# A change to a kernel

A Trainium2 kernel in raw Bass. Each change is traced through the code before it is run; then its result is given, and at the end why.

## The inputs

From the reference program:

~~~python
D_MODEL = 1024
BATCH = 1
SEQ = 512
DEPTH = 2
N_A = DEPTH // 2
N_B = DEPTH - N_A
N_VRES = max(N_A - 1, 0)
HEAD_DIM = 64
N_HEADS = D_MODEL // HEAD_DIM
D_FF = 4 * D_MODEL
DECAY_LORA = 64
AAA_LORA = 64
MV_LORA = 32
GATE_LORA = 160
Q_BLOCK = 128
N_MOD = 6
NORM_EPS = 1e-6
GN_EPS = 64e-5
L2_EPS = 1e-12
CTX_LEN = 256
GRID_W = 64
N_MIXERS = 2
EXPAND = 2
D_INNER = EXPAND * D_MODEL
MLSTM_HEADS = 4
MLSTM_HEAD_DIM = D_INNER // MLSTM_HEADS
CHUNK = 64
CONV_K = 3
FOURIER_GROUPS = 8
FOURIER_GROUP_DIM = D_INNER // FOURIER_GROUPS
N_MLSTM_LAYERS = (DEPTH + 1) // 2
N_FOURIER_LAYERS = DEPTH // 2
LAST_MLSTM = ((DEPTH - 1) // N_MIXERS) * N_MIXERS
EPS = 1e-6
H = MLSTM_HEADS
DH = MLSTM_HEAD_DIM
_drawn_inputs = setup_inputs
def setup_inputs(seed=0):
    out = dict(first_inputs(seed))
    for name, value in second_inputs(seed + 1).items():
        if name != "x":
            out[name + "_2"] = value
    return out
def setup_inputs(seed=0):
    import zlib
    import numpy as np
    out = dict(_drawn_inputs(seed))
    spreads = {}
    factors = {'rw_w1': 8.0,
     'rw_w2': 8.0,
     'rw_kk': 3.925,
     'rw_ka': 3.745,
     'rw_lnw': 4.175,
     'rw_lnb': 6.234,
     'kv_norm_g': 8.0,
     'kv_mod_b': 8.0,
     'kv_kg': 8.0,
     'fx_qg': 8.0,
     'm_conv_b_2': 2.97,
     'm_b_i_2': 8.0}
    for name, (base, spread) in spreads.items():
        noise = np.random.default_rng([zlib.crc32(name.encode()), seed]).standard_normal(out[name].shape)
        drawn = base * np.exp(spread * noise) if base else spread * noise
        out[name] = __import__('jax').numpy.asarray(drawn.astype(out[name].dtype))
    for name, factor in factors.items():
        out[name] = (out[name] * factor).astype(out[name].dtype)
    return out
~~~

## The kernel

This version passes the check below. Parts that the changes do not touch are left out, as marked.

~~~python
from contextlib import ExitStack
import numpy as np
import concourse.bass as bass
from concourse import mybir
F32 = mybir.dt.float32
F32R = mybir.dt.float32r
ACT = mybir.ActivationFunctionType
ALU = mybir.AluOpType
AX = mybir.AxisListType
ds = bass.ds
P = 128
T = 512
D = 1024
KT = D // P
TX = 256
TA = TX + T
NF = 4 * D // P
E2 = 2048
ET = E2 // P
# ... lines 20 to 25 stand in the diff
LAGGED = (*(f"{n}{j}" for n in ("kk_squared", "kk_summed", "scale_used", "centred", "bonus_used", "y_summed")
            for j in range(2)), "scale_spread",
          *(f"acc_free{b}" for b in range(NACC)), "mat_by_act", "mat_by_dve", "mid_ready", "qk_sum", "qk_sum",
          "o_gated", "gt_used0", "gt_used1", "gt_used2", "gt_used3")
HALF = 0.6065306597126334
NORM_EPS, GN_EPS = 1e-6, 64e-5
def cols(v):
    return np.ascontiguousarray(np.asarray(v).reshape(-1, P).T)
def blocks(w, width=256, kt=8):
    w = np.asarray(w)
    rows, n = w.shape
    b = w.reshape(rows // (P * kt), kt, P, n // width, width).transpose(3, 0, 2, 1, 4)
    b = b.reshape(-1, P, kt * width)
    out = np.zeros((b.shape[0], P, BLK), w.dtype)
    out[:, :, :kt * width] = b
    return out
# ... lines 42 to 45 left out
def stream(x):
    def mlp(i):
        up, down = x["mlp_up"][i], x["mlp_down"][i]
# ... lines 49 to 84 left out
    for h in range(4):
        c, after = slice(512 * h, 512 * (h + 1)), slice(512 * (h + 1), 512 * (h + 2))
# ... lines 87 to 93 left out
        g[:, :, :12 * P] = gate.reshape(1, P, -1)
        if h < 3:
            seq.append(("split", f"xm{h + 1}", blocks(w_in[:, after])))
        seq += [("split", f"q{h}", blocks(x["m_w_q_2"][0, h], 512, 4)),
                ("split", f"k{h}", blocks(x["m_w_k_2"][0, h], 512, 4)),
                ("raw", f"gate{h}", g)]
    f_in = x["f_w_in_2"][0]
    seq += [("split", "o", blocks(w_in[:, E2:2 * E2])),
# ... lines 102 to 109 stand in the diff
    for i in range(2):
        v[f"nmix{i}"] = cols(x["norm_mix_g"][i])
        v[f"nmlp{i}"] = cols(x["norm_mlp_g"][i])
        v[f"modb{i}"] = cols(x["mod_b"][i])
        v[f"adab{i}"] = cols(x["b_ada_2"][i])
        v[f"n2{i}"] = cols(x["norm_g_2"][i])
    v["c"] = cols(x["c"])
    v["c3"] = np.stack([cols(x["c"]), cols(x["c_2"]), cols(x["c_ctx_2"])], 1).reshape(P, -1)
# ... lines 118 to 136 left out
def constants():
# ... lines 138 to 143 left out
    up, upi = same * (i[:, None] < i[None]), same * (i[:, None] <= i[None])
    c["mrec"] = np.concatenate([up, upi], 1)
    c["m16"] = i[:, None] // 16 == i[None] // 16
    c["mlow16"] = c["m16"] * (i[:, None] > i[None])
    c["keep"] = np.tile(np.arange(T) % CH != 0, (P, 1))
    c["causal"] = np.where(i[None] <= i[:, None], 0.0, -1e30)
    c["fwd"] = (i[:, None] <= i[None]) * 1.0
    c["rev"] = (i[:, None] >= i[None]) * 1.0
    c["epsn"] = np.full((P, 1), NORM_EPS)
# ... lines 153 to 164 stand in the diff
    vec, con = vectors(x), constants()
    ch, tok = dft_tables()
    arrays = {
        "wst": np.concatenate([b for _, _, b in seq]),
        "vec": np.concatenate(list(vec.values()), 1),
        "con": np.concatenate(list(con.values()), 1),
        "xT": np.ascontiguousarray(np.asarray(x["x"])[0].T.reshape(KT, P, T).transpose(1, 0, 2)),
        "cT": np.ascontiguousarray(np.asarray(x["ctx_2"])[0].T.reshape(KT, P, TX).transpose(1, 0, 2)),
# ... lines 173 to 176 left out
    for table, parts in ((vat, vec), (cat, con)):
        at = 0
# ... lines 179 to 188 left out
class Engine:
    def __init__(self, book, name):
        self.book, self.name, self.latest = book, name, None
        self.made, self.took = {}, {}
    def up(self, sem):
        self.made[sem] = self.made.get(sem, 0) + 1
        self.latest = sem
        return sem, 1
    def up16(self, sem):
        self.made[sem] = self.made.get(sem, 0) + 16
        self.latest = sem
        return sem, 16
    def used(self, sem):
        return sem, self.book.base.get(sem, 0) + self.took[sem]
    def skip(self, sem, k):
        self.took[sem] = self.took.get(sem, 0) + k
    def last(self):
        return self.latest, self.book.base.get(self.latest, 0) + self.made[self.latest]
    def need(self, sem, k=1):
        self.took[sem] = self.took.get(sem, 0) + k
        return sem, self.book.base.get(sem, 0) + self.took[sem]
    def again(self, sem):
        n = self.took.get(sem, 0)
# ... lines 212 to 214 left out
        return [(sem, self.book.base.get(sem, 0) + n)]
    def loop(self, e, n, body):
        made, took, latest = dict(self.made), dict(self.took), self.latest
        body(Dry(), 0)
        dm = {s: v - made.get(s, 0) for s, v in self.made.items()}
        dt = {s: v - took.get(s, 0) for s, v in self.took.items()}
        def at(start, step, i):
            return {s: start.get(s, 0) + (i * step[s] if step[s] else 0) for s in step}
        self.latest = latest
        with e.Fori(0, n) as i:
# ... lines 225 to 249 stand in the diff
        ring_at = (nc.sbuf_base + 31) // 32 * 32
        fixed("split_ring", [P, 2 * SPL * BLK])
        whi, wlo = (nc.alloc_sbuf_tensor_at(n, [P, SPL, BLK], F32R, offset=ring_at + 4 * j * SPL * BLK)
                    for j, n in enumerate(("whi", "wlo")))
        scaled = nc.alloc_sbuf_tensor_at("scaled", [P, KT, 256], F32, offset=ring_at)
        csum = nc.alloc_sbuf_tensor_at("csum", [P, COND_TURN, 2, 256], F32, offset=ring_at + 4 * BLK)
        vec = fixed("vec_sb", [P, A["vec"].shape[1]])
        con = fixed("con_sb", [P, A["con"].shape[1]])
# ... lines 258 to 270 left out
        def tiles(name, at, n=None, dt=F32, shape=None):
            shape = shape or [P, n, T]
            words = int(np.prod(shape[1:]))
            assert at * T + words <= NT * T, (name, at, words, NT)
            if name not in named:
                named[name] = nc.alloc_sbuf_tensor_at(name, shape, dt, offset=off0 + at * 2048)
            return named[name]
        ps = ctx.enter_context(nc.psum_tensor("ps", [P, 8, 512], F32))
        def V(name, i=None, n=1):
            at, width = vat[name]
            return vec[:, at:at + width] if i is None else vec[:, at + i:at + i + n]
        def C(name):
            at, width = cat[name]
# ... lines 284 to 286 left out
        seqno, firsts, n_split, n_raw = [], {}, 0, 0
# ... lines 288 to 301 left out
        def settle(e):
            e.nop(nofuse=True)
        def load_weights(sp, upto):
            upto = min(upto, len(raws))
            while sent["dma"] < upto:
                r = sent["dma"]
                if r < RAW:
                    sp.dma_start(wraw[:, r], A["wst"][r]).then_inc(w_full[r], 16)
# ... lines 310 to 330 left out
        def split_weights(pool, upto):
            upto = min(upto, n_split)
            while sent["pool"] < upto:
# ... lines 334 to 340 left out
                def one(k, i):
# ... lines 342 to 347 left out
                    pool.tensor_tensor(wlo[:, s], wraw[:, f], whi[:, s].bitcast(F32),
                                       ALU.subtract).then_inc(w_split, 1)
# ... lines 350 to 366 left out
        acc_ready = sem("acc_ready")
        acc_free = [sem(f"acc_free{b}") for b in range(NACC)]
        turn = {"acc": 0}
        def block_of(e, q, i, xhi, xlo, nk, width, tokens=((0, T),), k0=0, first=True, final=True, m0=0, mn=None,
# ... lines 371 to 376 left out
            for m in range(width // P if mn is None else mn):
                for a, (t0, nt) in enumerate(tokens):
# ... lines 379 to 397 left out
                    if final:
                        o.then_inc(*PE.up(acc_ready))
        def tokens_of(e, q, i, xhi, xlo, nk=8, width=256):
# ... lines 401 to 404 left out
            for t in range(T // P):
# ... lines 406 to 416 left out
                o.then_inc(*PE.up(acc_ready))
# ... lines 418 to 421 left out
        def bank():
            b = turn["evac"] % NACC
            turn["evac"] += 1
            return b
        sq, rms, nt = (tiles(n, 24 + 2 * j, 2) for j, n in enumerate(("sq", "rms", "nt")))
        hh, hl = tiles("hh", 8, KT, F32R), tiles("hl", 16, KT, F32R)
# ... lines 428 to 443 left out
        def norm_dve(e, src, gain, shift=None, n=T, hi=None, lo=None, plain=None):
# ... lines 445 to 455 left out
            def low(k):
                e.wait_ge(*VE.need(sem("rounded")))
                e.scalar_tensor_tensor(lo(k), nt[:, k % 2, :n], shift(k), hi(k).bitcast(F32), ALU.add,
                                       ALU.subtract).then_inc(*VE.up(sem("x_ready")))
            for k in range(KT):
                if k >= 2 and not plain:
                    e.wait_ge(*VE.last())
                to = plain(k) if plain and shift is None else nt[:, k % 2, :n]
# ... lines 464 to 495 left out
        x_sb = tiles("x", 0, KT)
        phase_start()
        with nc.Block() as block:
            @block.sync
            def _(sp):
                sp.dma_start(vec[:], A["vec"]).then_inc(*SP.up16(sem("vec_loaded")))
                sp.dma_start(con[:], A["con"]).then_inc(*SP.up16(sem("con_loaded")))
                sp.dma_start(x_sb[:], A["xT"]).then_inc(*SP.up16(sem("x_loaded")))
                load_weights(sp, ahead("mod0")[0])
                sp.wait_ge(sem("vec_loaded"), 16)
                sp.wait_ge(sem("con_loaded"), 16)
                sp.wait_ge(sem("x_loaded"), 16)
            @block.gpsimd
            def _(pool):
                for k, name in enumerate(LAGGED):
                    pool.memset(started[:, k:k + 1], 0.0).then_inc(*GP.up(sem(name)))
                split_weights(pool, ahead("mod0")[1])
            @block.scalar
            def _(act):
                act.wait_ge(*AC.need(sem("vec_loaded"), 16))
                act.activation(cact[:], V("c"), ACT.Silu).then_inc(*AC.up(sem("cond")))
                act.activation(cact3[:].rearrange("p c k -> p (c k)"), V("c3"),
                               ACT.Silu).then_inc(*AC.up(sem("cond")))
            @block.tensor
            def _(pe):
                pe.wait_ge(*PE.need(sem("cond"), 2))
                cond_blocks(pe, "mod0", cact[:].rearrange("p (k c) -> p k c", c=1), 1, ps[:, 7, :])
            @block.vector
            def _(dve):
                dve.wait_ge(w_cond, firsts["mod0"][1] + 8)
                dve.wait_ge(*VE.need(sem("vec_loaded"), 16))
                dve.tensor_tensor(mod[0][:, :16], ps[:, 7, :16], V("modb0", 0, 16), ALU.add).then_inc(*VE.up(sem("dve")))
# ... lines 528 to 531 left out
            def _(dve):
                dve.memset(hpad[:, :, 0:1], 0.0).then_inc(*VE.up(sem("dve")))
                gains(dve, 0, V("nmix0"), mod[0][:, 8:16])
                norm_dve(dve, lambda k: x_sb[:, k], lambda k: coef[:, 0, k:k + 1], lambda k: mod[0][:, k:k + 1],
                         plain=lambda k: hpad[:, k, 1:])
            @block.scalar
            def _(act):
                norm_act(act, lambda k: x_sb[:, k], 7)
            @block.tensor
            def _(pe):
                norm_pe(pe, 7)
# ... lines 543 to 551 left out
        with nc.Block() as block:
            names = ("wr", "w1", "a1", "wk", "wv", "w2a2", "g1")
            @block.sync
            def _(sp):
                load_weights(sp, ahead(*names)[0])
            @block.gpsimd
            def _(pool):
                split_weights(pool, ahead(*names)[1])
# ... lines 560 to 576 left out
            def _(dve):
                def mixing(j, buf, done):
                    if done:
                        dve.wait_ge(*VE.need(acc_ready, done))
                    for k in range(KT + 1):
                        if k < KT:
                            dve.tensor_tensor(dif[:, k % 2], hpad[:, k, :T], hpad[:, k, 1:],
                                              ALU.subtract).then_inc(*VE.up(sem("dve")))
# ... lines 585 to 587 left out
                        if k:
                            dve.wait_ge(*VE.need(sem("mix_high")))
                            dve.tensor_tensor(buf[1][:, k - 1], mix[:, (k - 1) % 2], buf[0][:, k - 1].bitcast(F32),
                                              ALU.subtract).then_inc(*VE.up(sem("mix_ready")))
                def hidden_low(x, lo, hi):
                    dve.wait_ge(*VE.need(sem("hid_high")))
                    dve.tensor_tensor(lo, x, hi.bitcast(F32), ALU.subtract).then_inc(*VE.up(sem("hid_ready")))
# ... lines 595 to 606 left out
            def _(act):
                def high(buf, tiles_=range(KT)):
                    for k in tiles_:
                        act.wait_ge(*AC.need(sem("mixed")))
                        act.activation(buf[0][:, k], mix[:, k % 2], ACT.Copy).then_inc(*AC.up(sem("mix_high")))
                def read_out(dst, func, bias=0.0, rows=slice(0, P)):
                    b = bank()
                    act.wait_ge(*AC.need(acc_ready))
                    act.activation(dst, ps[rows, b], func, bias=bias).then_inc(*AC.up(acc_free[b]))
                def hidden(x, func, hi, rows=slice(0, P)):
                    read_out(x, func, rows=rows)
                    act.wait_ge(*AC.last())
                    act.activation(hi, x, ACT.Copy).then_inc(*AC.up(sem("hid_high")))
# ... lines 620 to 642 left out
        def work(name, n=1, shape=None):
            at = [next(w) for _ in range(n)]
# ... lines 645 to 679 left out
        with nc.Block() as block:
            @block.sync
            def _(sp):
                load_weights(sp, ahead("ada0c")[0])
# ... lines 684 to 710 left out
            def _(pe):
                n_act, n_dve = WKV_ACT, WKV_DVE
                def turn_of(e, i):
                    ready, last, made = {}, {}, {"a": 0, "v": 0}
                    seen, wanted = {"a": 0, "v": 0}, []
                    def wait_for_wanted():
                        for to, s, tot in (("a", ev_a, n_act), ("v", ev_v, n_dve)):
                            latest = max([n for t, n in wanted if t == to] + [0])
                            if latest > seen[to]:
                                e.wait_ge(s, book.base.get(s, 0) + i * tot + latest)
# ... lines 721 to 988 left out
            def _(dve):
                chain = sem("dve")
                at = vat["pair"][0]
# ... lines 992 to 1144 left out
        def one_of(buf, i):
            return buf[:, ds(i, 1)].rearrange("p a t -> p (a t)")
# ... lines 1147 to 1160 left out
            def _(sp):
                load_weights(sp, ahead(*names)[0])
            @block.gpsimd
            def _(pool):
                split_weights(pool, ahead(*names)[1])
            @block.tensor
            def _(pe):
                block_of(pe, firsts["g2"][1], 0, sgh, sgl, 2, D)
                pe.wait_ge(*PE.need(sem("x_ready"), KT))
                linear(pe, "wo", hh, hl)
            @block.scalar
            def _(act):
                for k in range(KT):
                    act.wait_ge(*AC.need(acc_free[k % NACC]))
                    act.activation(hh[:, k], yg[:, k % 2], ACT.Copy).then_inc(*AC.up(sem("rounded")))
                act.dma_start(x_sb[:], A["xT"]).then_inc(*AC.up16(sem("x_again")))
# ... lines 1177 to 1212 left out
                def _(dve):
                    norm_dve(dve, lambda k: x_sb[:, k], lambda k: coef[:, gain_no, k:k + 1],
                             lambda k: shift[:, k:k + 1], hi=lambda k: hh[:, k], lo=lambda k: hl[:, k])
                @block.scalar
                def _(act):
                    norm_act(act, lambda k: x_sb[:, k], 7, lambda k: shift[:, k:k + 1], hi=lambda k: hh[:, k])
                @block.tensor
                def _(pe):
                    norm_pe(pe, 7)
# ... lines 1222 to 1224 left out
        def mlp_phase(layer):
            order = [("up", 0), ("up", 1), ("down", 0), ("up", 2), ("down", 1), ("up", 3), ("down", 2), ("down", 3)]
# ... lines 1227 to 1230 left out
                def _(sp):
                    load_weights(sp, ahead(*names)[0])
                @block.gpsimd
                def _(pool):
                    split_weights(pool, ahead(*names)[1])
                @block.tensor
                def _(pe):
                    for name, (what, q) in zip(names, order):
                        if what == "up":
                            linear(pe, name, hh, hl)
                        else:
                            pe.wait_ge(*PE.need(sem("mid_ready"), KT))
                            linear(pe, name, midh[q % 2], midl[q % 2])
# ... lines 1244 to 1293 left out
            def _(sp):
                load_weights(sp, ahead(*names)[0])
            @block.gpsimd
            def _(pool):
                split_weights(pool, ahead(*names)[1])
            @block.tensor
            def _(pe):
                linear(pe, "kvk", hh, hl)
                block_of(pe, firsts["kvf"][1], 0, hh, hl, KT, P)
                for j in range(4):
                    tokens_of(pe, firsts["kvv"][1] + j, 0, hh, hl)
# ... lines 1305 to 1343 left out
            def _(sp):
                load_weights(sp, ahead("fq")[0])
            @block.gpsimd
            def _(pool):
                split_weights(pool, ahead("fq")[1])
            @block.tensor
            def _(pe):
                linear(pe, "fq", hh, hl)
# ... lines 1352 to 1407 left out
            def _(dve):
                dve.wait_ge(*VE.need(sem("f_turned")))
                dve.tensor_copy(ftok[:], ps[:, 7, :64].rearrange("p (t h) -> p t h", h=16)).then_inc(*VE.up(sem("dve")))
                dve.wait_ge(*VE.need(sem("qk_rms")))
                dve.reciprocal(qk_rms[:], qk_rms[:]).then_inc(*VE.up(sem("qk_inverse")))
# ... lines 1413 to 1564 left out
            def _(sp):
                load_weights(sp, ahead("fo")[0])
            @block.gpsimd
            def _(pool):
                split_weights(pool, ahead("fo")[1])
            @block.tensor
            def _(pe):
                linear(pe, "fo", oh, ol)
            @block.vector
            def _(dve):
                add_to_x(dve, lambda m: mod[1][:, ds(16 + m, 1)])
# ... lines 1576 to 1581 left out
                def _(dve):
                    norm_dve(dve, lambda k: x[:, k], lambda k: g[:, k:k + 1],
                             plain=lambda k: out_tiles[:, k])
                @block.scalar
                def _(act):
                    norm_act(act, lambda k: x[:, k], 7)
                @block.tensor
                def _(pe):
                    norm_pe(pe, 7)
# ... lines 1591 to 1595 left out
        d_keep = nc.dram_tensor("d_keep", (P, KT, T), F32, kind="Internal").ap()
        for src, gain_no, shift, part, n in ((x_sb, 5, ada0[:, 0, 0:8], LAT, T), (ctx_sb, 6, ada0[:, 1, 0:8],
                                                                                   slice(0, TX), TX)):
            phase_start()
            with nc.Block() as block:
                @block.sync
                def _(sp):
                    if n == TX:
                        sp.dma_start(d_keep, x_sb[:]).then_inc(*SP.up16(sem("x_kept")))
                        sp.wait_ge(*SP.need(sem("x_kept"), 16))
                @block.vector
                def _(dve):
                    norm_dve(dve, lambda k: src[:, k], lambda k: coef[:, gain_no, k:k + 1],
                             lambda k: shift[:, k:k + 1], n=n, hi=lambda k: h2h[:, k, part],
                             lo=lambda k: h2l[:, k, part])
                @block.scalar
                def _(act):
                    norm_act(act, lambda k: src[:, k], 7, lambda k: shift[:, k:k + 1], n=n, hi=lambda k: h2h[:, k, part])
                    if n == T:
                        act.dma_start(ctx_sb[:], A["cT"]).then_inc(*AC.up16(sem("ctx_loaded")))
                        act.wait_ge(*AC.last())
                @block.tensor
                def _(pe):
                    norm_pe(pe, 7, n=n)
# ... lines 1620 to 1625 left out
        rowt = fixed("rowt", [P, NACC])
# ... lines 1627 to 1629 left out
        d_x = nc.dram_tensor("d_x", (4, P, 4, T), F32, kind="Internal").ap()
        d_h = nc.dram_tensor("d_h", (4, P, 4, T), F32, kind="Internal").ap()
        spans = ((0, TX), (TX, T))
        KS = 512 ** -0.5
        order = [("xm", 0, n) for n in range(8)]
# ... lines 1635 to 1639 left out
        with nc.Block() as block:
# ... lines 1641 to 1645 left out
            def _(sp):
                load_weights(sp, ahead(*names)[0])
            @block.gpsimd
            def _(pool):
                split_weights(pool, ahead(*names)[1])
            @block.tensor
            def _(pe):
                made = [0]
                def bank_free():
                    made[0] += 1
                    return [taken(*order[made[0] - 1 - NACC])] if made[0] > NACC else []
                def tile_bank():
                    b = turn["acc"] % NACC
                    turn["acc"] += 1
                    for w in bank_free():
                        pe.wait_ge(*w)
                    return b
# ... lines 1663 to 1666 left out
                for h in range(HM):
# ... lines 1668 to 1670 left out
                    for s in range(6):
# ... lines 1672 to 1674 left out
                        o.then_inc(*PE.up(acc_ready))
# ... lines 1676 to 1690 left out
                    for s in range(6):
# ... lines 1692 to 1695 left out
                        o.then_inc(*PE.up(acc_ready))
            @block.scalar
            def _(act):
                def read_out(dst, n, **kw):
                    b = bank()
                    act.wait_ge(*AC.need(acc_ready))
                    act.activation(dst, ps[:, b, :n], ACT.Copy, **kw).then_inc(*AC.up(acc_taken))
# ... lines 1703 to 1705 left out
                def silu(h, m):
# ... lines 1707 to 1710 left out
                    act.dma_start(d_x[h, :, m], xc[:, m % 2, LAT]).then_inc(*AC.up16(sem(f"skip_sent{m % 2}")))
                    act.activation(xch[:, m], xc[:, m % 2], ACT.Copy).then_inc(*AC.up(sem("xc_high")))
                for m in range(4):
                    xm_tile(0, m)
                for h in range(HM):
# ... lines 1716 to 1724 left out
                    act.dma_start(d_v[h], ssb[:]).then_inc(*AC.up16(sem("v_sent")))
# ... lines 1726 to 1733 left out
                    act.dma_start(d_s[h], ssb[:]).then_inc(*AC.up16(sem("s_sent")))
# ... lines 1735 to 1738 left out
            def _(dve):
# ... lines 1740 to 1762 left out
                def low(m):
                    dve.wait_ge(*VE.need(sem("xc_high")))
                    dve.tensor_tensor(xcl[:, m], xc[:, m % 2], xch[:, m].bitcast(F32),
                                      ALU.subtract).then_inc(*VE.up(sem("xc_ready")))
                    dve.wait_ge(*VE.last())
                for h in range(HM):
# ... lines 1769 to 1773 left out
                    dve.wait_ge(w_cond, firsts[f"gate{h}"][1] + 1)
# ... lines 1775 to 1789 left out
            def _(act):
                act.wait_ge(*AC.need(sem("gz_ready")))
                act.activation(gl[:], gz[:], ACT.Abs).then_inc(*AC.up(sem("gl")))
                act.wait_ge(*AC.last())
                act.activation(gl[:], gl[:], ACT.Exp, scale=-1.0).then_inc(*AC.up(sem("gl")))
                act.wait_ge(*AC.last())
                act.activation(gl[:], gl[:], ACT.Ln, bias=1.0).then_inc(*AC.up(sem("gl")))
# ... lines 1797 to 1825 left out
            def _(pe):
                pe.wait_ge(*PE.need(sem("gate_rows"), 4))
                for d in range(2):
                    for s in range(6):
                        o = pe.transpose(ps[:, 7, 24 * d + 4 * s:24 * d + 4 * s + 4], gnat[:, d, P * s:P * s + P],
                                         ident[:4, :4])
                o.then_inc(*PE.up(sem("g_turned")))
# ... lines 1833 to 1845 left out
        with nc.Block() as block:
            @block.sync
            def _(sp):
                for i in range(HM):
                    if i:
                        sp.wait_ge(*SP.need(sem("sw_ready"), len(parts)))
                    sp.dma_start(sld[:], d_s[i]).then_inc(*SP.up16(sem("s_in")))
                    for m in range(4):
                        if i:
                            sp.wait_ge(*SP.need(sem("h_done")))
                        sp.dma_start(vld[:, :, P * m:P * m + P],
                                     d_v[i, :, :, P * m:P * m + P]).then_inc(*SP.up16(sem(f"v_in{m}")))
# ... lines 1858 to 1912 left out
            def _(act):
                def spread_taken(n):
                    act.wait_ge(*AC.need(sem("spread")))
                    if n < 2:
                        act.activation(mb[:, n], ps[:, 6 + n], ACT.Copy).then_inc(*AC.up(sem("spread_taken")))
# ... lines 1918 to 1928 left out
                def result(i, m):
# ... lines 1930 to 1932 left out
                    act.activation(hb[i % 2][:, m], ps[:, m], ACT.Copy).then_inc(*AC.up(sem("h_taken")))
                def send(i):
                    act.wait_ge(*AC.need(sem("h_normed")))
                    act.dma_start(d_h[i], hb[i % 2][:]).then_inc(*AC.up16(sem("h_sent")))
# ... lines 1937 to 2034 left out
        y_sb = tiles("y_sb", 32, 16)
        skip_sb = tiles("skip_sb", 48, 16)
        yh, yl = tiles("yh", 48, 16, F32R), tiles("yl", 32, 16, F32R)
        gt_, yz = tiles("gt_", 64, 4), tiles("yz", 68, 4)
        def gated(e, func, free=None):
            for j in range(4):
                b = bank()
                for w in free(j) if free else ():
                    e.wait_ge(*w)
                e.wait_ge(*AC.need(acc_ready))
# ... lines 2045 to 2062 stand in the diff
            @block.tensor
            def _(pe):
                linear(pe, "o", h2h, h2l, tokens=((TX, T),))
            @block.scalar
            def _(act):
                AC.loop(act, 4, lambda e, i: gated(e, ACT.Sigmoid, lambda j: AC.again(sem(f"gt_used{j}"))))
# ... lines 2069 to 2076 stand in the diff
                        e.wait_ge(*VE.need(acc_free[j]))
                        e.tensor_tensor(y, y, gt_[:, j], ALU.mult).then_inc(*VE.up(sem(f"gt_used{j}")))
                        e.wait_ge(*VE.last())
                        e.scalar_tensor_tensor(y, one_of(skip_sb, 4 * i + j), vec[:, ds(vat["skip"][0] + 4 * i + j, 1)],
                                               y, ALU.mult, ALU.add).then_inc(*VE.up(sem("dve")))
                VE.loop(dve, 4, four)
        def silu_phase(name, xhi, xlo, **kw):
            phase_start()
            with nc.Block() as block:
                @block.sync
                def _(sp):
                    load_weights(sp, ahead(name)[0])
                @block.gpsimd
                def _(pool):
                    split_weights(pool, ahead(name)[1])
                @block.tensor
                def _(pe):
                    linear(pe, name, xhi, xlo, **kw)
                @block.scalar
                def _(act):
                    def four(e, i):
                        gated(e, ACT.Silu)
                        for j in range(4):
                            e.wait_ge(*AC.need(sem(f"gated{j}")))
                            settle(e)
                            e.activation(one_of(yh, 4 * i + j), yz[:, j], ACT.Copy).then_inc(*AC.up(sem("y_high")))
                    AC.loop(act, 4, four)
                @block.vector
                def _(dve):
                    def four(e, i):
# ... lines 2107 to 2110 left out
                        for j in range(4):
                            e.wait_ge(*VE.need(sem("y_high")))
                            e.tensor_tensor(one_of(yl, 4 * i + j), yz[:, j], one_of(yh, 4 * i + j).bitcast(F32),
                                            ALU.subtract).then_inc(*VE.up(sem("dve")))
                        e.wait_ge(*VE.last())
                    VE.loop(dve, 4, four)
        def wide_out(name, gate):
            phase_start()
            with nc.Block() as block:
                @block.sync
                def _(sp):
                    load_weights(sp, ahead(name)[0])
                @block.gpsimd
                def _(pool):
                    split_weights(pool, ahead(name)[1])
                @block.tensor
                def _(pe):
                    q = firsts[name][1]
                    def pair(e, i):
                        for j in range(2):
                            open_bank = {}
                            for k in range(2):
                                block_of(e, q + 2 * j + k, 4 * i, yh, yl, KT, 256, k0=KT * k, first=k == 0,
                                         final=k == 1, open_bank=open_bank)
                    PE.loop(pe, 2, pair)
                @block.vector
                def _(dve):
# ... lines 2138 to 2216 stand in the diff
        plain_norm(x_sb, V("normf"), res)
        phase_start()
# ... lines 2219 to 2226 stand in the diff
    x = {k: np.asarray(v) for k, v in inputs.items()}
    arrays, plan, vat, cat = layout(x)
    nc = bacc.Bacc("TRN2", target_bir_lowering=False, num_devices=1)
    A = {n: nc.dram_tensor(n, a.shape, F32, kind="ExternalInput").ap() for n, a in arrays.items()}
    out = nc.dram_tensor("out", (P, KT, T), F32, kind="ExternalOutput").ap()
    program(nc, A, out, plan, vat, cat)
    r = run_bass_kernel_spmd(nc, [arrays], core_ids=[0])
    got = np.asarray(r.results[0]["out"])
    return np.ascontiguousarray(got.transpose(2, 1, 0).reshape(1, T, D))
~~~

## The check

Each version is built for the chip and then run in the instruction-level simulator with its race detector on. The run must end, and the outputs must be finite and agree with the reference within bounds. A version can fail by a data race, a semaphore race, a deadlock, NaN or inf, wrong values, a read of memory that it has not written, or a refusal by the build. The simulator fills memory that was never written with NaN and refuses most reads of bytes that still belong to an earlier tile.

## Change 1, to the kernel above

~~~diff
--- before.py
+++ after.py
@@ -20,6 +20,7 @@
 CH = 64
 NC = T // CH
 BLK = 2048
+HC = 257
 RAW, SPL = 2, 2
 COND_TURN = 10
 NACC = 4
@@ -102,8 +103,8 @@
             ("split", "z", blocks(w_in[:, 2 * E2:])),
             ("split", "mo", blocks(x["m_w_out_2"][0])),
             ("split", "fu", blocks(f_in[:, :E2])),
-            ("split", "fz", blocks(f_in[:, E2:])),
-            ("split", "fo2", blocks(x["f_w_out_2"][0]))]
+            ("split", "fz", blocks(np.asarray(f_in)[:, E2 + folded_channels()])),
+            ("split", "fo2", blocks(np.asarray(x["f_w_out_2"][0])[folded_channels()]))]
     return seq
 def vectors(x):
     v = {}
@@ -153,12 +154,18 @@
     c["zero"] = np.zeros((P, 1))
     c["epsg"] = np.full((P, 1), GN_EPS)
     return {k: np.asarray(v, np.float32) for k, v in c.items()}
+def folded_channels():
+    order = [np.concatenate([np.arange(P), [P], np.arange(2 * P - 1, P, -1)]) + 2 * P * g for g in range(ET // 2)]
+    return np.concatenate(order)
 def dft_tables():
-    a = 2 * np.pi * (np.arange(256)[:, None] * np.arange(256)[None] % 256) / 256
-    ch = np.concatenate([np.cos(a), np.sin(a)], 1).reshape(2, P, 512).transpose(1, 0, 2)
-    b = 2 * np.pi * (np.arange(T)[:, None] * np.arange(T)[None] % T) / T
+    a = 2 * np.pi * (np.arange(256)[:, None] * np.arange(P + 1)[None] % 256) / 256
+    sin = np.sin(a[:, :P])
+    ch = np.concatenate([np.cos(a), sin], 1).reshape(2, P, HC).transpose(1, 0, 2)
+    b = 2 * np.pi * (np.arange(T)[:, None] * np.arange(HC)[None] % T) / T
     f = (T * 256) ** -0.5
-    tok = np.stack([np.cos(b) * f, -np.sin(b) * f]).reshape(2, 4, P, T).transpose(2, 0, 1, 3)
+    low = -np.sin(b) * f
+    low[:, [0, HC - 1]] = 0.0
+    tok = np.stack([np.cos(b) * f, low]).reshape(2, 4, P, HC).transpose(2, 0, 1, 3)
     return ch.reshape(P, -1).astype(np.float32), tok.reshape(P, -1).astype(np.float32)
 def layout(x):
     seq = stream(x)
@@ -225,25 +232,49 @@
             self.made, self.took = at(made, dm, i), at(took, dt, i)
             body(e, i)
         self.made, self.took = at(made, dm, n), at(took, dt, n)
+class Signal:
+    def __init__(self, by, handle):
+        self.by, self.handle, self.base, self.made = by, handle, 0, 0
+    def inc(self):
+        self.made += 1
+        return self.handle, 1
+    def dma(self):
+        self.made += 16
+        return self.handle, 16
+    def at(self, n):
+        return self.handle, self.base + n
 class Book:
     def __init__(self, nc, ctx):
         self.nc, self.ctx, self.base, self.sems = nc, ctx, {}, {}
+        self.spare, self.live = {}, []
         self.engines = [Engine(self, n) for n in ("pe", "act", "dve", "pool", "sp")]
     def sem(self, name):
         if name not in self.sems:
             self.sems[name] = self.ctx.enter_context(self.nc.semaphore(name))
         return self.sems[name]
+    def flag(self, by, name):
+        spare = self.spare.setdefault(by, [])
+        s = spare.pop() if spare else Signal(by, self.ctx.enter_context(self.nc.semaphore(name)))
+        self.live.append(s)
+        return s
+    def release(self):
+        for s in self.live:
+            s.base, s.made = s.base + s.made, 0
+            self.spare[s.by].append(s)
+        self.live = []
     def phase(self):
         for g in self.engines:
             for s, n in g.made.items():
                 self.base[s] = self.base.get(s, 0) + n
             g.made, g.took, g.latest = {}, {}, None
+        self.release()
 def program(nc, A, out, plan, vat, cat):
     ctx = ExitStack()
     with ctx:
         book = Book(nc, ctx)
         PE, AC, VE, GP, SP = book.engines
         sem = book.sem
+        signal = book.flag
         def fixed(name, shape, dt=F32):
             return ctx.enter_context(nc.sbuf_tensor(name, shape, dt))
         wraw = fixed("wraw", [P, RAW, BLK])
@@ -2045,18 +2076,18 @@
                 e.activation(gt_[:, j], ps[:, b], func).then_inc(*AC.up(acc_free[b]))
         phase_start()
         with nc.Block() as block:
-            names = ("o",)
+            x_back = signal("sp", "x_back")
+            y_in = [signal("sp", f"y_and_skip_in{h}") for h in range(4)]
             @block.sync
             def _(sp):
                 for h in range(4):
-                    sp.dma_start(y_sb[:, 4 * h:4 * h + 4], d_h[h]).then_inc(*SP.up16(sem(f"y_in{h}")))
-                    sp.dma_start(skip_sb[:, 4 * h:4 * h + 4], d_x[h]).then_inc(*SP.up16(sem(f"skip_in{h}")))
-                sp.dma_start(x_sb[:], d_keep).then_inc(*SP.up16(sem("x_back")))
+                    sp.dma_start(y_sb[:, 4 * h:4 * h + 4], d_h[h]).then_inc(*y_in[h].dma())
+                    sp.dma_start(skip_sb[:, 4 * h:4 * h + 4], d_x[h]).then_inc(*y_in[h].dma())
+                sp.dma_start(x_sb[:], d_keep).then_inc(*x_back.dma())
                 load_weights(sp, ahead("o")[0])
-                sp.wait_ge(*SP.need(sem("x_back"), 16))
+                sp.wait_ge(*x_back.at(16))
                 for h in range(4):
-                    sp.wait_ge(*SP.need(sem(f"y_in{h}"), 16))
-                    sp.wait_ge(*SP.need(sem(f"skip_in{h}"), 16))
+                    sp.wait_ge(*y_in[h].at(32))
             @block.gpsimd
             def _(pool):
                 split_weights(pool, ahead("o")[1])
@@ -2069,8 +2100,7 @@
             @block.vector
             def _(dve):
                 for h in range(4):
-                    dve.wait_ge(*VE.need(sem(f"y_in{h}"), 16))
-                    dve.wait_ge(*VE.need(sem(f"skip_in{h}"), 16))
+                    dve.wait_ge(*y_in[h].at(32))
                 def four(e, i):
                     for j in range(4):
                         y = one_of(y_sb, 4 * i + j)
@@ -2138,79 +2168,137 @@
                     add_to_x(dve, gate)
         silu_phase("z", h2h, h2l, tokens=((TX, T),))
         wide_out("mo", lambda m: ada0[:, 0, ds(16 + m, 1)])
-        dch, dtok = tiles("dch", 24, shape=[P, 2, 512]), tiles("dtok", 64, shape=[P, 2, 4, T])
-        u_sb, ucs = tiles("u_sb", 26, 4), tiles("ucs", 48, 8)
+        dch, dtok = tiles("dch", 24, shape=[P, 2, HC]), tiles("dtok", 66, shape=[P, 2, 4, HC])
+        u_sb, bsin, mid_row = tiles("u_sb", 26, 4), tiles("bsin", 30, shape=[P, 2, HC]), tiles("mid_row", 65, shape=[8, T])
+        ucs = tiles("ucs", 48, shape=[P, 8, 4, HC])
         sq, rms, nt = (tiles(n, 24 + 2 * j, 2) for j, n in enumerate(("sq", "rms", "nt")))
         norm_phase(7, ada1[:, 0:8])
+        NG = 8
         phase_start()
         with nc.Block() as block:
-            f_taken, per_turn = sem("f_taken"), 16
-            def ftaken(i, n):
-                return f_taken, book.base.get(f_taken, 0) + NACC + per_turn * i + n + 1
+            u_read, spec_done = signal("act", "u_read"), signal("pe", "spectrum_done")
+            spec_act, spec_dve = signal("act", "spectrum_read_by_act"), signal("dve", "spectrum_read_by_dve")
+            cos_done, sin_done, sin_read = signal("pe", "cos_done"), signal("pe", "sin_done"), signal("act", "sin_read")
+            y_done, y_mirrored = signal("dve", "y_half_done"), signal("act", "y_mirrored")
+            tables_in = signal("sp", "tables_in")
+            mid_row_ready, mid_placed = signal("act", "mid_row_ready"), signal("sp", "mid_row_placed")
             @block.sync
             def _(sp):
-                sp.dma_start(dch[:].rearrange("p a c -> p (a c)"), A["dch"]).then_inc(*SP.up16(sem("dch_in")))
-                sp.dma_start(dtok[:].rearrange("p a b c -> p (a b c)"), A["dtok"]).then_inc(*SP.up16(sem("dtok_in")))
+                sp.dma_start(dch[:].rearrange("p a c -> p (a c)"), A["dch"]).then_inc(*tables_in.dma())
+                sp.dma_start(dtok[:].rearrange("p a b c -> p (a b c)"), A["dtok"]).then_inc(*tables_in.dma())
                 load_weights(sp, ahead("fu")[0])
+                sp.wait_ge(*y_mirrored.at(2 * NG))
+                sp.wait_ge(*mid_row_ready.at(2))
+                sp.dma_start(y_sb[0:1, 1::2, :], mid_row[:]).then_inc(*mid_placed.dma())
+                sp.wait_ge(*mid_placed.at(16))
             @block.gpsimd
             def _(pool):
                 split_weights(pool, ahead("fu")[1])
             @block.tensor
             def _(pe):
-                pe.wait_ge(*PE.need(sem("dch_in"), 16))
-                pe.wait_ge(*PE.need(sem("dtok_in"), 16))
-                def two_groups(e, i):
-                    made, seen = [0], [-NACC - 1]
-                    def wait_taken(n):
-                        if n > seen[0]:
-                            e.wait_ge(*ftaken(i, n))
-                            seen[0] = n
-                    def bank_free():
-                        made[0] += 1
-                        seen[0] = made[0] - 1 - NACC
-                        return [ftaken(i, seen[0])]
-                    def tile_bank(operand):
-                        b = turn["acc"] % NACC
-                        turn["acc"] += 1
-                        made[0] += 1
-                        wait_taken(max(made[0] - 1 - NACC, operand))
-                        return b
-                    for h in range(2):
-                        block_of(e, firsts["fu"][1] + h, 2 * i, hh, hl, KT, 256, bank_free=bank_free)
-                    for h in range(2):
-                        for t in range(4):
-                            b = tile_bank(2 * h + 1)
-                            for k in range(2):
-                                o = e.matmul(ps[:, b], u_sb[:, 2 * h + k, P * t:P * t + P], dch[:, k], start=k == 0,
-                                             stop=k == 1)
-                            o.then_inc(*PE.up(acc_ready))
-                    for h in range(2):
-                        for m in range(2):
-                            b = tile_bank(4 + 4 * h)
-                            for t in range(4):
-                                wait_taken(4 + 4 * h + t)
-                                for c in range(2):
-                                    o = e.matmul(ps[:, b], ucs[:, 4 * h + t, 256 * c + P * m:256 * c + P * m + P],
-                                                 dtok[:, c, t], start=t == 0 and c == 0, stop=t == 3 and c == 1)
-                            o.then_inc(*PE.up(acc_ready))
-                PE.loop(pe, 4, two_groups)
+                made = [0]
+                def bank_free():
+                    made[0] += 1
+                    return [u_read.at(made[0] - NACC)] if made[0] > NACC else []
+                def project(g):
+                    block_of(pe, firsts["fu"][1] + g, 0, hh, hl, KT, 256, bank_free=bank_free)
+                def channels(g):
+                    pe.wait_ge(*u_read.at(2 * g + 2))
+                    for t in range(4):
+                        b = 4 + t % 2
+                        n = 2 * g + t // 2
+                        if n:
+                            pe.wait_ge(*(spec_dve if t % 2 else spec_act).at(n))
+                        for k in range(2):
+                            o = pe.matmul(ps[:, b, :HC], u_sb[:, 2 * (g % 2) + k, P * t:P * t + P], dch[:, k],
+                                          start=k == 0, stop=k == 1)
+                        o.then_inc(*spec_done.inc())
+                def positions(g):
+                    pe.wait_ge(*spec_act.at(2 * g + 2))
+                    pe.wait_ge(*spec_dve.at(2 * g + 2))
+                    if g:
+                        pe.wait_ge(*sin_read.at(g))
+                    for t in range(4):
+                        o = pe.matmul(ps[:, 7, :HC], ucs[:, g, t, P + 1:], dtok[:, 1, t], start=t == 0, stop=t == 3)
+                    o.then_inc(*sin_done.inc())
+                    if g:
+                        pe.wait_ge(*y_done.at(2 * g))
+                    for t in range(4):
+                        o = pe.matmul(ps[:, 6, :HC], ucs[:, g, t, :P], dtok[:, 0, t], start=t == 0, stop=t == 3)
+                    o.then_inc(*cos_done.inc())
+                def middle():
+                    pe.wait_ge(*spec_act.at(2 * NG))
+                    pe.wait_ge(*spec_dve.at(2 * NG))
+                    for t in range(4):
+                        o = pe.matmul(ps[:NG, 5, :HC], ucs[:, :, t, P], dtok[:, 0, t], start=t == 0, stop=t == 3)
+                    o.then_inc(*spec_done.inc())
+                project(0)
+                project(1)
+                pe.wait_ge(*tables_in.at(32))
+                channels(0)
+                for g in range(2, NG):
+                    project(g)
+                    positions(g - 2)
+                    channels(g - 1)
+                positions(NG - 2)
+                channels(NG - 1)
+                middle()
+                positions(NG - 1)
             @block.scalar
             def _(act):
-                for j in range(NACC):
-                    act.activation(rowt[:, j:j + 1], con[:, 0:1], ACT.Copy).then_inc(*AC.up(f_taken))
-                def two_groups(e, i):
-                    for n in range(per_turn):
-                        b = bank()
-                        e.wait_ge(*AC.need(acc_ready))
-                        if n < 4:
-                            to = u_sb[:, n]
-                        elif n < 12:
-                            to = ucs[:, n - 4]
-                        else:
-                            to = one_of(y_sb, 4 * i + n - 12)
-                            settle(e)
-                        e.activation(to, ps[:, b], ACT.Copy).then_inc(*AC.up(f_taken))
-                AC.loop(act, 4, two_groups)
+                def project(g):
+                    for k in range(2):
+                        act.wait_ge(*AC.need(acc_ready))
+                        if k == 0 and g >= 2:
+                            act.wait_ge(*spec_done.at(4 * (g - 1)))
+                        act.activation(u_sb[:, 2 * (g % 2) + k], ps[:, (2 * g + k) % NACC], ACT.Copy).then_inc(*u_read.inc())
+                def channels(g):
+                    for t in (0, 2):
+                        act.wait_ge(*spec_done.at(4 * g + t + 1))
+                        act.activation(ucs[:, g, t], ps[:, 4, :HC], ACT.Copy).then_inc(*spec_act.inc())
+                def positions(g):
+                    act.wait_ge(*sin_done.at(g + 1))
+                    if g >= 2:
+                        act.wait_ge(*y_done.at(2 * (g - 1)))
+                    act.activation(bsin[:, g % 2], ps[:, 7, :HC], ACT.Copy).then_inc(*sin_read.inc())
+                    act.wait_ge(*y_done.at(2 * g + 2))
+                    for m in range(2):
+                        act.activation(y_sb[:, 2 * g + m, HC:], y_sb[:, 2 * g + 1 - m, HC - 2:0:-1],
+                                       ACT.Copy).then_inc(*y_mirrored.inc())
+                def middle():
+                    act.wait_ge(*spec_done.at(4 * NG + 1))
+                    act.activation(mid_row[:, :HC], ps[:NG, 5, :HC], ACT.Copy).then_inc(*mid_row_ready.inc())
+                    act.wait_ge(*mid_row_ready.at(1))
+                    act.activation(mid_row[:, HC:], mid_row[:, HC - 2:0:-1], ACT.Copy).then_inc(*mid_row_ready.inc())
+                project(0)
+                project(1)
+                channels(0)
+                for g in range(2, NG):
+                    project(g)
+                    positions(g - 2)
+                    channels(g - 1)
+                positions(NG - 2)
+                channels(NG - 1)
+                middle()
+                positions(NG - 1)
+            @block.vector
+            def _(dve):
+                def channels(g):
+                    for t in (1, 3):
+                        dve.wait_ge(*spec_done.at(4 * g + t + 1))
+                        dve.tensor_copy(ucs[:, g, t], ps[:, 5, :HC]).then_inc(*spec_dve.inc())
+                def positions(g):
+                    dve.wait_ge(*sin_read.at(g + 1))
+                    dve.wait_ge(*cos_done.at(g + 1))
+                    for m, op in enumerate((ALU.add, ALU.subtract)):
+                        dve.tensor_tensor(y_sb[:, 2 * g + m, :HC], ps[:, 6, :HC], bsin[:, g % 2], op).then_inc(*y_done.inc())
+                channels(0)
+                for g in range(1, NG):
+                    if g >= 2:
+                        positions(g - 2)
+                    channels(g)
+                positions(NG - 2)
+                positions(NG - 1)
         silu_phase("fz", hh, hl)
         wide_out("fo2", lambda m: ada1[:, ds(16 + m, 1)])
         res = tiles("res", 32, KT)
@@ -2219,8 +2307,9 @@
         with nc.Block() as block:
             @block.sync
             def _(sp):
-                sp.dma_start(out, res[:]).then_inc(*SP.up16(sem("out_written")))
-                sp.wait_ge(*SP.need(sem("out_written"), 16))
+                out_written = signal("sp", "out_written")
+                sp.dma_start(out, res[:]).then_inc(*out_written.dma())
+                sp.wait_ge(*out_written.at(16))
 def kernel(**inputs):
     import concourse.bacc as bacc
     from concourse.bass_utils import run_bass_kernel_spmd
~~~

### Trace

1. Hunks in order.
 - `HC = 257` is a new constant.
 - `stream` permutes the `fz` columns and `fo2` rows by `folded_channels()`.
 - `dft_tables` shrinks: `ch` to [2, P, 257] and `tok` to [2, 4, P, 257], with columns 0 and 256 of the sine part zeroed.
 - `Signal` and `Book.flag/release` add pooled semaphores with a base.
 - Phase "o" moves `y_in`, `skip_in` and `x_back` to signals; each `y_in[h]` takes two DMAs and is waited at 32.
 - The `fu` phase gets new tiles (`dch`, `dtok`, `bsin`, `mid_row`, `ucs`). Banks 0-3 serve projections, 4 and 5 spectra, 5 the middle row, 6 cosine and 7 sine. New straight-line programs stand on PE, ACT and DVE, and SP gains waits and the `mid_row` DMA.
 - `out_written` becomes a signal.

2. Channel fold. For m=0 partition j is channel j; for m=1 partition 0 is channel 128 and partition j is 256-j, matching `[P]` then `arange(2P-1, P, -1)`. Cosine is equal and sine negated between j and 256-j, hence `ALU.add` and `ALU.subtract`. Is partition 0 of m=1 wrong? It first gets channel 0's cosine; the sine column for channel 0 is zero, so the mirror into m=0 is right, and the `mid_row` DMA then overwrites it after `sp.wait_ge(*y_mirrored.at(2 * NG))`. The arithmetic holds.

3. Mirror shapes. `HC:` of 512 is 255 elements; `HC - 2:0:-1` runs 255 down to 1, also 255. Token 257 takes 255 = 512-257. Good.

4. Space in units of 512 words. `dch` 514 words occupies 24 to 25.004; `u_sb` 26-30; `bsin` 30 to 31.004; `y_sb` from 32; `ucs` 8224 words, 48 to 64.06; `mid_row` 65; `dtok` 2056 words, 66 to 70.02. `yz` already reaches 72. No two of these overlap.

5. Signals. Two DMAs on one semaphore could mislead a wait below the total, but `at(32)` needs all 32 increments. A reused signal starts from `s.base + s.made`, added at `phase()`: `tables_in` reuses `y_in3` with base 32 and waits for 64. The counts agree.

6. Projection banks. ACT reads `(2 * g + k) % NACC` while `block_of` is given its bank by omitted lines, presumably through `turn["acc"]`. In phase "o" DVE waits `acc_free[j]` for `gt_[:, j]`, while ACT raises `acc_free[b]` with `b = bank()`; this fits a start at bank 0. The fifth tile waits `u_read.at(1)`, the read that frees bank 0.

7. Banks 6 and 7. Sine for g waits `sin_read.at(g)`; cosine for g waits `y_done.at(2 * g)`; `bsin[g % 2]` for g waits `y_done.at(2 * (g - 1))`, the end of DVE's reads for g-2. The hazards are ordered. Whether the three in-order programs can all advance is a separate question.

8. First trips. PE runs project 0 and 1, then channels(0). There, t=0 and t=1 have n=0 and no wait; t=2 has n=1 and waits `spec_act.at(1)`; t=3 waits `spec_dve.at(1)`. ACT in channels(0) waits `spec_done` 1, then 3; DVE waits 2, then 4. All proceed, ending with `spec_done`=4, `spec_act`=2, `spec_dve`=2.

9. Next, g=2 on PE and ACT: `project(g)`, `positions(g - 2)`, `channels(g - 1)`. ACT's project(2) waits `spec_done.at(4)`, which is met. PE's positions(0) waits `spec_act.at(2)` and `spec_dve.at(2)`, met, and raises `sin_done` and `cos_done` to 1. ACT's positions(0) copies bank 7 to `bsin[:, 0]`, so `sin_read`=1, and then stops at `act.wait_ge(*y_done.at(2 * g + 2))`, that is `y_done` ≥ 2.

10. Who raises `y_done`? Only DVE's positions. DVE's program is `channels(0)`, then for g=1 `if g >= 2` is false, so `channels(1)` comes before `positions(0)`, which stands at g=2. So DVE must finish channels(1) first: `spec_done.at(6)` for t=1 and `spec_done.at(8)` for t=3.

11. Can PE reach `spec_done`=8? PE's channels(1) first waits `u_read.at(4)`, already met. At t=0, n=2 and `spec_act.at(2)` holds, giving 5. At t=1, `spec_dve.at(2)` holds, giving 6, so DVE copies t=1 and `spec_dve` becomes 3. At t=2, n = 2*1 + 2//2 = 3, so PE waits `spec_act.at(3)`.

12. Third increment of `spec_act`: ACT's channels(1), t=0, which ACT's program puts after positions(0). ACT is held inside positions(0) on `y_done` ≥ 2.
 - PE waits on ACT (`spec_act` 3).
 - ACT waits on DVE (`y_done` 2).
 - DVE waits on PE (`spec_done` 8, held at 6).

13. Could another source break the ring? `Signal.inc` for `spec_act` is called only in ACT's `channels`, and for `y_done` only in DVE's `positions`. Reordering cannot help either: the PE's reorder window in the Trainium skill pulls weight loads ahead but keeps matmuls in program order, and the ScalarE and VectorE queues are strict FIFO. The stop does not depend on timing.

14. Remaining places. The DMA `y_sb[0:1, 1::2, :]` from `mid_row[:]` pairs [1, 8, 512] with [8, 512], equal in elements; whether the builder wants equal ranks is not shown. The DVE adds take one PSUM and one SBUF operand, which is legal. Matmul outputs of 257 words fit one bank.

15. Weighing. The ring among PE, ACT and DVE at the first positions(0) is certain on every schedule. It is met before any output of the phase is mirrored, and no printed line gives an earlier data fault. The forecast is that the run will stop with PE, ACT and DVE waiting on each other. The DMA rank question is the only rival, as a build refusal.

Verdict before the run: it deadlocks (chance of passing: 3 in 100).

### Result

The version deadlocked.

~~~text
DeadlockException: Deadlock detected!
simulate(): machine quiescent with 26 timeline(s) still parked — deadlock:
  Core 0: ACT waits for DVE, DVE waits for PE, PE waits for ACT.
  The program has branches, so an instruction said to be still to come may never run.
  Core 0: ACT is stuck at I-18222 (Activation, kernel.py:2266): y_half_done (Sem24
~~~

## Trying a fix

Steps 10 to 12 found this ring. The message's ACT, DVE and PE are its three members, and `y_half_done` at I-18222 is `y_done`, wanted by ACT's `positions(0)`. The text is cut after `Sem24`. DVE's program must run each `positions` before the next `channels`, as PE's and ACT's do.

~~~diff
--- before.py
+++ after.py
@@ -2295,8 +2295,6 @@
                 channels(0)
                 for g in range(1, NG):
-                    if g >= 2:
-                        positions(g - 2)
+                    positions(g - 1)
                     channels(g)
-                positions(NG - 2)
                 positions(NG - 1)
         silu_phase("fz", hh, hl)
~~~

All three engines now run `positions(g - 1)` before `channels(g)`, so `y_done` reaches 2 without `spec_done` 8. DVE still makes 16 `spec_dve` and 16 `y_done` increments, so no count or tile changes. The build reached the simulator, which retires the refusal feared in step 14. The remaining risk is a data fault in the phase that the stop hid, such as the bank start resting on left-out lines. Chance of passing: 88 in 100.

The patched version passed the check.

The pass confirms the new DVE order and that no later fault in this phase fails the check; the patched version was not run on a chip. It cures the ring and drops no wait. "Must run" is too strong: ACT's wait `y_done.at(2 * g + 2)` with its mirror, moved out of `positions(g)` to after `channels(g + 1)`, would open this ring too. Given up is DVE's lag of one stage.

## Why change 1 failed

The deciding rule is the one of step 13: each engine runs its program in order, so a wait blocks every increment written after it. Before the change ACT was the only reader of the phase's banks and took the tiles in PE's order, with no DVE program to fall out of step.

A chip would hang too. The Trainium skill's page on debugging hangs lists an unsatisfiable set of semaphore waits as a cause, and the ring does not depend on timing.

The trace in hindsight. The forecast before the first run was right, and steps 10 to 12 decided it. Step 4 is wrong in one point: it names `yz` and then says that no two of these overlap, but `yz` lies at 68 to 72 and shares 68 to 70.02 with `dtok`. The two are used in different phases, so this had no part in the failure.

Step 6 rested on left-out lines for the bank that `block_of` takes, and said "presumably"; the patched version passes with that bank order unchanged. Step 14 left open whether the builder accepts the `y_sb[0:1, 1::2, :]` DMA from `mid_row[:]`. The failing version was already simulated, so the build did not refuse it, and the patched version reaches the end of its run with that transfer.

To carry over. When several engines run stages that wait on one another, write each engine's stage order side by side and check that no wait stands before an increment of the same engine that is needed, directly or through further engines, to satisfy that wait. Here the first stage where `positions(0)` and `channels(1)` meet shows the ring.
